# A change to a kernel

A Trainium2 kernel in raw Bass. Each change is traced through the code before it is run; then its result is given, and at the end why.

## The inputs

From the reference program:

~~~python
D_MODEL = 1024
BATCH = 1
SEQ = 256
DEPTH = 1
DEC_BATCH = 1
DEC_SEQ = 2048
PAST_LEN = 128
N_ATTN_HEADS = 4
QK_DIM = 64
V_DIM = 2 * QK_DIM
ATTN_WIDTH = N_ATTN_HEADS * V_DIM
QK_WIDTH = N_ATTN_HEADS * 2 * QK_DIM
N_FOURIER_GROUPS = 4
FOURIER_GROUP_DIM = 128
FOURIER_WIDTH = N_FOURIER_GROUPS * FOURIER_GROUP_DIM
MIX_WIDTH = ATTN_WIDTH + FOURIER_WIDTH
IN_WIDTH = 2 * QK_WIDTH + ATTN_WIDTH + FOURIER_WIDTH
D_FF = -(-8 * D_MODEL // (3 * 256)) * 256
ROPE_THETA = 10000.0
Q_BLOCK = 128
LN_EPS = 1e-5
ALPHA = (2 * DEPTH) ** 0.25
BETA = (8 * DEPTH) ** -0.25
N_MOD = 6
kernel_name = 'hymba_fnet_diffattn_deepnorm_encoder'
_drawn_inputs = setup_inputs
def setup_inputs(seed: int = 0) -> dict:
    key = jax.random.key(seed)
    ks = jax.random.split(key, 24)
    nrm = lambda k, shape, s: jax.random.normal(k, shape, jnp.float32) * s
    w_in = nrm(ks[4], (DEPTH, D_MODEL, IN_WIDTH), D_MODEL ** -0.5)
    v_scale = jnp.concatenate([jnp.ones((2 * QK_WIDTH,), jnp.float32),
                               jnp.full((ATTN_WIDTH,), BETA, jnp.float32),
                               jnp.ones((FOURIER_WIDTH,), jnp.float32)])
    w_in = w_in * v_scale
    return {
        'x_prompt': nrm(ks[0], (BATCH, SEQ, D_MODEL), 1.0),
        'x_sample': nrm(ks[1], (DEC_BATCH, DEC_SEQ, D_MODEL), 1.0),
        'c_prompt': nrm(ks[2], (BATCH, D_MODEL), 1.0),
        'c_sample': nrm(ks[3], (DEC_BATCH, D_MODEL), 1.0),
        'w_ada': nrm(ks[5], (DEPTH, D_MODEL, N_MOD * D_MODEL), 0.1 * D_MODEL ** -0.5),
        'b_ada': nrm(ks[6], (DEPTH, N_MOD * D_MODEL), 0.01),
        'w_in': w_in,
        'lambda_q1': nrm(ks[7], (DEPTH, QK_DIM), 0.1),
        'lambda_k1': nrm(ks[8], (DEPTH, QK_DIM), 0.1),
        'lambda_q2': nrm(ks[9], (DEPTH, QK_DIM), 0.1),
        'lambda_k2': nrm(ks[10], (DEPTH, QK_DIM), 0.1),
        'subln_g': 1.0 + nrm(ks[11], (DEPTH, V_DIM), 0.02),
        'w_fourier': nrm(ks[12], (DEPTH, N_FOURIER_GROUPS, FOURIER_GROUP_DIM, FOURIER_GROUP_DIM), FOURIER_GROUP_DIM ** -0.5),
        'w_out': nrm(ks[13], (DEPTH, MIX_WIDTH, D_MODEL), BETA * MIX_WIDTH ** -0.5),
        'ln1_g': 1.0 + nrm(ks[14], (DEPTH, D_MODEL), 0.02),
        'ln1_b': nrm(ks[15], (DEPTH, D_MODEL), 0.02),
        'w_gate': nrm(ks[16], (DEPTH, D_MODEL, D_FF), BETA * D_MODEL ** -0.5),
        'w_up': nrm(ks[17], (DEPTH, D_MODEL, D_FF), BETA * D_MODEL ** -0.5),
        'w_down': nrm(ks[18], (DEPTH, D_FF, D_MODEL), BETA * D_FF ** -0.5),
        'ln2_g': 1.0 + nrm(ks[19], (DEPTH, D_MODEL), 0.02),
        'ln2_b': nrm(ks[20], (DEPTH, D_MODEL), 0.02),
    }
def setup_inputs(seed=0):
    import zlib
    import numpy as np
    out = dict(_drawn_inputs(seed))
    spreads = {}
    factors = {'lambda_q1': 31.712,
     'lambda_k1': 49.64,
     'lambda_q2': 24.467,
     'lambda_k2': 38.392,
     'subln_g': 61.69,
     'ln1_g': 23.651,
     'ln1_b': 23.459,
     'ln2_g': 23.545,
     'ln2_b': 24.214,
     'w_gate': 4.852,
     'w_up': 4.733,
     'w_down': 4.731}
    for name, (base, spread) in spreads.items():
        noise = np.random.default_rng([zlib.crc32(name.encode()), seed]).standard_normal(out[name].shape)
        drawn = base * np.exp(spread * noise) if base else spread * noise
        out[name] = __import__('jax').numpy.asarray(drawn.astype(out[name].dtype))
    for name, factor in factors.items():
        out[name] = (out[name] * factor).astype(out[name].dtype)
    return out
~~~

## The kernel

This version passes the check below. Parts that the changes do not touch are left out, as marked.

~~~python
from contextlib import ExitStack
import math
import concourse.bass as bass
from concourse import mybir
F32 = mybir.dt.float32
F32R = mybir.dt.float32r
ALU = mybir.AluOpType
ACT = mybir.ActivationFunctionType
AX_X = mybir.AxisListType.X
P = 128
D = 1024
KD = D // P
PROMPT, SAMPLE = 256, 2048
PT, ST = PROMPT // P, SAMPLE // P
NT = PT + ST
# ... lines 16 to 21 left out
EPS = 1e-5
# ... lines 23 to 36 left out
    def sem(self, name):
        self.sems.append(self.nc.alloc_semaphore(f"{self.tag}_{name}"))
        return self.sems[-1]
# ... lines 40 to 68 left out
def project(nc, keep, x, cT, w_ada, b_ada, lam_in, mod_rows, w_in, w_hi, rope, qs_d, ks_d, v_d, up_d, fold_d, b0_d, mid_d, q_landed, k_first, stored):
    with ExitStack() as ctx:
# ... lines 71 to 77 left out
        stats, mv = s.sb("stats", [P, 2, 2, 6]), s.sb("mv", [P, 2, 4])
# ... lines 79 to 113 left out
        var_done, rstd_done, xn_done, tp_done = s.sem("var_done"), s.sem("rstd_done"), s.sem("xn_done"), s.sem("tp_done")
# ... lines 115 to 253 left out
        def _(act):
            def split_h(t):
# ... lines 256 to 258 left out
                nc.scalar.activation(h_hi[:, t % 2, :, :], h_raw[:], ACT.Copy).then_inc(hhi_done, 1)
            def split_qk(t):
# ... lines 261 to 263 left out
                nc.scalar.activation(qk_hi[:], qk_tp[:], ACT.Copy).then_inc(qkhi_done, 1)
            def split_w(n):
# ... lines 266 to 268 left out
                nc.scalar.activation(w_hi[:, k, at], place, ACT.Copy).then_inc(w_hi_done, 1)
# ... lines 270 to 274 left out
            nc.scalar.activation(h_hi[:, 0, 0:KD // 2, :], h_raw[:, 0:KD // 2, :], ACT.Copy).then_inc(hhi_half, 1)
            act.wait_ge(h_done, 1)
            nc.scalar.activation(h_hi[:, 0, KD // 2:, :], h_raw[:, KD // 2:, :], ACT.Copy).then_inc(hhi_done, 1)
            for n in range(10, SPLIT_AHEAD):
                split_w(n)
            for t in range(NT):
# ... lines 281 to 289 left out
                nc.scalar.activation(v_out[:], acc[:, 2, :], ACT.Copy).then_inc(v_done, 1)
# ... lines 291 to 295 left out
                nc.scalar.activation(u[:, t % 4, :], acc[:, 3, :], ACT.Copy).then_inc(u_done, 1)
        @block.gpsimd
        def _(pool):
            def rstd(t):
                pool.wait_ge(var_done, t + 1)
                nc.gpsimd.tensor_tensor(mv[:, t % 2, 3:4], mv[:, t % 2, 2:3], keep["minus_half"][:], ALU.pow).then_inc(rstd_done, 1)
# ... lines 302 to 436 left out
        def _(dve):
            half = QK // 2
            def norm(t):
# ... lines 440 to 444 left out
                nc.vector.bn_aggr(mv[:, slot, 0:2], stats[:, slot, :, :])
                dve.drain()
                nc.vector.tensor_scalar(mv[:, slot, 2:3], mv[:, slot, 1:2], EPS, None, ALU.add).then_inc(var_done, 1)
                dve.wait_ge(rstd_done, t + 1)
                nc.vector.tensor_scalar(x_in[:, slot, :], x_in[:, slot, :], mv[:, slot, 0:1], mv[:, slot, 3:4],
# ... lines 450 to 638 left out
def attention(nc, keep, w_hi, q_landed, k_first, left, qs_d, ks_d, v_d, att_d, ahead, up_d, tab_p, w_f, chan):
    with ExitStack() as ctx:
# ... lines 641 to 683 left out
        bound_done, var_done, zs_done = s.sem("bound_done"), s.sem("var_done"), s.sem("zs_done")
# ... lines 685 to 851 left out
        def _(act):
            def take(key):
                act.wait_ge(ring_full, place[key] + 1)
            def store_weights(C, item):
# ... lines 856 to 865 left out
                nc.scalar.activation(dst, src, ACT.Copy).then_inc(ring_read, 1)
            def exponential(N, mp, h):
# ... lines 868 to 873 left out
                if is_prompt(N):
                    act.wait_ge(bound_done, quad_of(N) - 1)
                    for i in range(4):
                        cols = slice(i * PROMPT, (i + 1) * PROMPT)
                        m = nc.scalar.activation(e[:, cols], sc[:, x % 3, cols], ACT.Exp, bias=bias[:, i:i + 1], scale=SC,
                                                 accum_out=total[:, quad_of(N) % 2, mp, i:i + 1])
                else:
                    m = nc.scalar.activation(e[:, h * HALF:(h + 1) * HALF], sc[:, x % 3, :], ACT.Exp, bias=bias[:, 0:1], scale=SC,
                                             accum_out=sums[:, N % 2, h, mp:mp + 1])
                m.then_inc(exp_done, 1)
            for N in range(LAST_STEP):
                C = N - 2
                for g in range(4):
                    for m in quads_with(turned_in, N) if g == 0 else ():
# ... lines 888 to 890 left out
                        nc.scalar.activation(o_sum[:, m % 2, :], o[:], ACT.Copy).then_inc(osum_done, 1)
                    for m in quads_with(turned_in, N) if g == 1 else ():
# ... lines 893 to 895 left out
                        nc.scalar.activation(y[:, m % 2, :, :], ring[:], ACT.Copy, scale=keep["lam_scale"][:, 0:1]).then_inc(ring_read, 1)
                    for m in quads_with(lambda m: turned_in(m) + 2, N) if g == 3 else ():
# ... lines 898 to 900 left out
                        nc.scalar.activation(f_raw[:, m % 2, :], ring[:], ACT.Copy, scale=keep["subln_g"][:, 0:1]).then_inc(ring_read, 1)
# ... lines 902 to 907 left out
        def _(pool):
            pool.wait_ge(ready, 1)
            def bounds(m):
                pool.wait_ge(ratio_done, last_of(m) + 1)
                if m >= 4:
                    pool.wait_ge(var_done, m - 3)
# ... lines 914 to 920 left out
            def squares(m):
                pool.wait_ge(ring_read, place["y", m] + 1)
                if m:
                    pool.wait_ge(var_done, m)
                nc.gpsimd.tensor_tensor(y2[:], y[:, m % 2], y[:, m % 2], ALU.mult).then_inc(y2_done, 1)
            def rescale(m):
                slot = m % 2
                pool.wait_ge(var_done, m + 1)
                nc.gpsimd.tensor_tensor(rstd[:, slot], var[:, slot], halves[:], ALU.pow)
# ... lines 930 to 956 left out
        def _(dve):
            projection_stored(dve)
            nc.vector.memset(halves[:], -0.5)
            nc.vector.memset(coef[:, 0, :], EPS)
# ... lines 961 to 1003 left out
            def variance(m):
# ... lines 1005 to 1019 left out
                nc.vector.tensor_scalar(var[:, slot], var[:, slot], 1e-30, None, ALU.max).then_inc(var_done, 1)
# ... lines 1021 to 1062 left out
def fourier_to_end(nc, keep, ahead, x, fold_d, b0_d, mid_d, up_d, tab_p, tab_s, signs, att_d, w_out, mod_rows, ln1_g, ln1_b, x1_d, h7_d,
                   a_d, dn7_d, out_d, w_gu, w_dn, ln2_g, ln2_b, y):
    with ExitStack() as ctx:
# ... lines 1066 to 1153 left out
        QUEUE = NT // 2
        UNITS = 3 * QUEUE
        STAGE = 7
        W_AT = ((14336, 15360, 16384), (23552, 24576, 25600), (18432, 19456, 26624), (28672, 7168, 8192),
                (29696, 30720, 31744), (33792, 34816, 11264), (12288, 13312, 21504))
        A_AT = (10240, 17408, 27648, 9216, 32768, 20480, 22528)
        W_FREE = ((0, 0, 0, 2), (0, 0, 0, 4), (2, 2, 1, 6), (2, 3, 3, 7), (4, 4, 4, 3), (5, 5, 6, 5), (7, 7, 7, 7))
        A_FREE = (0, 1, 2, 3, 5, 6, 7)
        PIECES = [(c, p, t) for c, ts in ((0, (0, 1, 2, 3)), (1, (0, 1, 2)), (2, (3,)), (2, (0, 1, 2))) for p in range(OPERANDS) for t in ts]
        stage = cut_plain(13824, 512, "i", i=STAGE)
        a_in = [plain[:, at + i * 512:at + (i + 1) * 512] for at in (0, 4096) for i in range(4)] + [ahead[:, i, :] for i in range(4)]
        SLOTS = len(a_in)
        SUM_PLACE = ((1, 1), (0, 1), (1, 0))
        outs = [cut_plain(at, 512, "c d", c=2, d=2) for at in (2048, 10240, 15360)]
        back = [cut_plain(at, D, "c", c=2) for at in (6144, 8192)]
        gate2 = plain[:, 12288:12288 + D]
        norm_g, norm_b = (plain[:, 13312 + i * D:13312 + (i + 1) * D] for i in range(2))
        mv = s.sb("mv", [P, 4, 7])
        stats2 = mv1
        raw_landed, io_landed, alt_landed = s.sem("raw_landed"), s.sem("io_landed"), s.sem("alt_landed")
        wsum_done = s.sem("wsum_done")
        whi_done, wlo_done = s.sem("whi_done"), s.sem("wlo_done")
        h_landed = [s.sem(f"h_landed{i}") for i in range(14)]
        hhi_done, hlo_pool, hlo_dve = s.sem("hhi_done"), s.sem("hlo_pool"), s.sem("hlo_dve")
        prod_done, x_done, silu_done = s.sem("prod_done"), s.sem("x_done"), s.sem("silu_done")
        part_taken = s.sem("part_taken")
        mult_done = s.sem("mult_done")
        a_stored = [s.sem("a_stored0"), s.sem("a_stored1")]
        dnt_landed, t_done, t_stored = s.sem("dnt_landed"), s.sem("t_done"), s.sem("t_stored")
        stage_landed = [s.sem(f"stage_landed{i}") for i in range(STAGE)]
        w2hi_done, w2lo_pool, w2lo_dve = s.sem("w2hi_done"), s.sem("w2lo_pool"), s.sem("w2lo_dve")
        asum_done, s_stored = s.sem("asum_done"), s.sem("s_stored")
        a2_landed = [s.sem(f"a2_landed{i}") for i in range(SLOTS)]
        a2hi_done, a2lo_done = s.sem("a2hi_done"), s.sem("a2lo_done")
        down_done, first_done, taken = s.sem("down_done"), s.sem("first_done"), s.sem("taken")
        back_landed = [s.sem("back_landed0"), s.sem("back_landed1")]
# ... lines 1190 to 1196 stand in the diff
                step(G // PARTS, G % PARTS, G)
        def place_of(F):
            return "io" if F == 2 else "alt" if F > 2 and F % 2 == 0 else "raw"
        def raw_rows(F, i):
            return {"io": io[:, i, :], "alt": alt[:, i, :], "raw": raw[:, i, :, :].rearrange("p h c -> p (h c)")}[place_of(F)]
        def raw_block(F, i, h):
            return raw_rows(F, i)[:, h * 512:(h + 1) * 512]
        def raw_ready(F):
            sem = {"io": io_landed, "alt": alt_landed, "raw": raw_landed}[place_of(F)]
            return sem, 32 * sum(place_of(f) == place_of(F) for f in range(F + 1))
        def sums_of(F):
            return (both, less) if F else (io[:, 0, :512], io[:, 0, 512:])
        def operand(F, j):
            both, less = sums_of(F)
            return (raw_block(F, 0, 0), less, raw_block(F, 1, 0), raw_block(F, 0, 1), raw_block(F, 1, 1), both, less)[j]
        def opens_next(b, part):
            return b < BLOCKS - 1 and part == PARTS - 2
        def closes(b, part):
            return b < BLOCKS - 1 and part == PARTS - 1
        END = PARTS * BLOCKS - 1
        def h_place(b, j):
            if b == 0:
                return j
            return ((7, 8), (5, 6))[b - 1][j] if j < 2 else h_place(b - 1, j - 2)
        def h_hi(b, j):
            return h_places[h_place(b, j)][0]
        def h_lo(b, j):
            return h_places[h_place(b, j)][1]
        def down_of(b, part):
            if b == 1 and part < PARTS - 3:
                return part
            return part + 6 if b == 2 and 2 <= part < 5 else None
        def chunk_of(b, j, q):
            return CHUNKS7 * b + PAIRS * j + q
        def on_vector(b, j):
            if b == 0:
# ... lines 1233 to 1323 left out
        def _(sp):
# ... lines 1325 to 1460 left out
                    sp.wait_ge(s_stored, 48 * (END + 1))
                k, n = FIRST_PAIR[c], pairs_in(u)
                sp.dma_start(a_in[r % SLOTS][:, 0:n * P], a_d[q, p, :, k:k + n, :].rearrange("p t z -> p (t z)")).then_inc(
                    a2_landed[r % SLOTS], 16)
            def store_out(u):
                c, q = divmod(u, QUEUE)
                sp.wait_ge(joined, 2 * (u + 1))
                sp.dma_start(out_d[c, q], outs[out_place(u)][:].rearrange("p c d z -> p (c d z)")).then_inc(stored_by(u)[0], 16)
            def load_back(u):
                c, q = divmod(u, QUEUE)
                if u < 2:
                    sp.wait_ge(wlo_done, OPERANDS * PHASES)
                    for i in range(2):
                        sp.wait_ge(a_stored[i], 64 * (END // 2 + 1 - i))
                        sp.wait_ge(x1_stored[i], 16 * NT // 2)
                    sp.wait_ge(s_stored, 48 * (END + 1))
                elif u < 2 * QUEUE + 2:
                    sp.wait_ge(joined, 2 * (u - 1))
                else:
                    sp.wait_ge(var_done, 2 * (u - 2 * QUEUE - 1))
                if c:
                    sp.wait_ge(*stored_by(u - QUEUE))
                    sp.dma_start(back[u % 2][:].rearrange("p c z -> p (c z)"), out_d[c - 1, q]).then_inc(back_landed[u % 2], 16)
                else:
                    for i in range(2):
                        sp.dma_start(back[u % 2][:, i, :], x1_d[FFN_ORDER[2 * q + i]]).then_inc(back_landed[u % 2], 16)
            def load_gate2(u):
                if u:
                    sp.wait_ge(joined, 2 * u)
                row = int(u % QUEUE != QUEUE - 1)
                sp.dma_start(gate2, mod_rows[row:row + 1, G2 * D:(G2 + 1) * D].to_broadcast([P, D])).then_inc(gate2_landed, 16)
            def rows_of_the_norm():
                for done in pieces_read():
                    sp.wait_ge(*done)
                sp.dma_start(norm_g, ln2_g.to_broadcast([P, D])).then_inc(row2_landed, 16)
                sp.dma_start(norm_b, ln2_b.to_broadcast([P, D])).then_inc(row2_landed, 16)
# ... lines 1497 to 1503 stand in the diff
            sp.dma_start(mid_raw, mid_d).then_inc(small_landed, 16)
            sp.dma_start(across_raw, signs[0:1, :]).then_inc(small_landed, 16)
            for i in range(2, CHUNKS):
                load_chunk(i)
                if i % 2 and i // 2 - 1 < KD:
                    load_wo(i // 2 - 1)
                if i == 8:
                    load_x(0)
                    load_gate(1)
                    sp.wait_ge(chan_done, 1)
                    sp.dma_start(norm1_b, ln1_b.to_broadcast([P, D])).then_inc(row1_landed, 16)
                if i == 12:
                    sp.wait_ge(chunk_used, PT + 1)
                    load_m(0)
                    load_m(1)
            sp.wait_ge(oplo_done, CHUNKS)
            sp.wait_ge(tablo_done, CHUNKS)
            sp.wait_ge(wo_lo_done, KD)
            load_gate(0)
            sp.dma_start(norm1_g, ln1_g.to_broadcast([P, D])).then_inc(row1_landed, 16)
            for r in range(NT - 1):
                if r == 10:
                    weights(0)
                if r + 2 < NT:
                    load_m(r + 2)
                if r == 16:
                    for c in (9, 10, 11, 12, 13, 4, 5):
                        hidden(0, c // PAIRS, c % PAIRS)
                if r + 1 < NT:
                    load_x(r + 1)
                if r == 15:
                    operands_stored(PT + TILES)
                    for c in range(4):
                        hidden(0, c // PAIRS, c % PAIRS)
                    weights(1)
                    for c in (6, 7, 8):
# ... lines 1540 to 1593 left out
            for u in range(UNITS):
                for r in range(SLOTS + OPERANDS * u, min(SLOTS + OPERANDS * (u + 1), OPERANDS * UNITS)):
# ... lines 1596 to 1600 left out
                if u + 1 < UNITS:
# ... lines 1602 to 1610 left out
            finish(UNITS - 2)
            finish(UNITS - 1)
            for i in range(3):
                sp.wait_ge(*stored_by(UNITS - 1 - i))
        @block.scalar
        def _(act):
            def split_chunk(i):
# ... lines 1618 to 1621 left out
                nc.scalar.activation(tab_hi[:, i % 2, :], tab_raw[i % 3], ACT.Copy).then_inc(tabhi_done, 1)
# ... lines 1623 to 1626 left out
                nc.scalar.activation(op_hi[:, i % 3, :], op_raw[i % 3], ACT.Copy).then_inc(ophi_done, 1)
            def split_wo(k):
                act.wait_ge(wo_landed[k % 2], 16 * (k // 2 + 1))
                nc.scalar.activation(wo_hi[:, k, :], wo_raw[:, k % 2, :], ACT.Copy).then_inc(wo_hi_done, 1)
            def split_sums(part):
# ... lines 1632 to 1634 left out
                for g in range(GROUPS):
                    nc.scalar.activation(sum_hi[:, g, :], bank[:, first_bank(part) + g, :], ACT.Copy).then_inc(shi_done, 1)
            def take_direct(part):
                for g in range(GROUPS):
# ... lines 1639 to 1641 left out
                    nc.scalar.activation(direct[:, g, :], bank[:, first_bank(part) + g, :], ACT.Copy).then_inc(direct_done, 1)
            def split_m(t):
# ... lines 1644 to 1648 left out
                nc.scalar.activation(m_hi[:, t % 2, HEADS:, :], f_of(t), ACT.Copy).then_inc(mhi_done, 1)
            def modulate(t):
# ... lines 1651 to 1655 left out
                for k in range(KD):
                    m = nc.scalar.activation(h2[:, t % 2, k, :], tp[:, k, :], ACT.Identity,
                                             bias=keep["mod"][:, 2 * KD + k, g:g + 1],
                                             scale=keep["mod"][:, 3 * KD + k, g:g + 1])
                m.then_inc(h2_done, 1)
            def moments1(t):
# ... lines 1662 to 1668 left out
                nc.scalar.activation(x1_n, rows, ACT.Copy, accum_out=at[:, 0:1])
                act.drain()
                nc.scalar.activation(at[:, 4:5], at[:, 0:1], ACT.Copy, scale=-1.0 / D)
# ... lines 1672 to 1674 left out
            def normalise1(t):
                act.wait_ge(rstd2_done, t + 1)
                nc.scalar.activation(x1_n[:], x1[:, t % 2, :], ACT.Identity, bias=mv1[:, 1, t % 2, 5:6],
                                     scale=mv1[:, 1, t % 2, 3:4]).then_inc(n2_done, 1)
            def split_w(F, j):
# ... lines 1680 to 1689 left out
                nc.scalar.activation(w_hi[:, j, :], operand(F, j), ACT.Copy).then_inc(whi_done, 1)
            def split_h(b, j):
# ... lines 1692 to 1703 left out
                for q in range(PAIRS):
                    act.wait_ge(*h_ready(b, PAIRS * j + q))
                    src = h_in(b, PAIRS * j + q).rearrange("p (k t) -> p k t", t=P)
                    nc.scalar.activation(h_hi(b, j)[:, :, q * P:(q + 1) * P], src, ACT.Copy).then_inc(hhi_done, 1)
            def copy_first(F, dst):
                act.wait_ge(prod_done, OPERANDS * F + 1)
                nc.scalar.activation(dst, part_bank(F, 0), ACT.Copy).then_inc(x_done, 1)
# ... lines 1711 to 1718 left out
                copy_first(2 * G, sils[G % 2][:, 0, 0, :])
            def silu(G, i, c):
                act.wait_ge(part_taken, (OPERANDS - 1) * 2 * G + 3 + A_ORDER.index((i, c)))
                tile = sils[G % 2][:, i, c, :]
                nc.scalar.activation(tile, tile, ACT.Silu).then_inc(silu_done, 1)
            def split_piece(m):
                c, p, t = PIECES[m]
                act.wait_ge(stage_landed[m % STAGE], 16 * (m // STAGE + 1))
                act.wait_ge(*piece_free(m))
                nc.scalar.activation(w2(p, t)[0], stage[:, m % STAGE, :], ACT.Copy).then_inc(w2hi_done, 1)
            def split_a2(u, p):
                act.wait_ge(*a2_ready(p, u))
                act.wait_ge(*a2_free(p, u))
                nc.scalar.activation(a2(p, u)[0], a2_raw(p, u), ACT.Copy).then_inc(a2hi_done, 1)
            def first_of_unit(u):
                act.wait_ge(down_done, OPERANDS * u + 1)
                if u < 2:
                    act.wait_ge(wlo_done, OPERANDS * PHASES)
                elif u < 2 * QUEUE + 2:
                    act.wait_ge(*stored_by(u - 2))
                elif u == 2 * QUEUE + 2:
                    for done in pieces_read():
                        act.wait_ge(*done)
                else:
                    act.wait_ge(*stored_by(u - 3))
                nc.scalar.activation(outs[out_place(u)][:, 0, 0, :], out_bank(OPERANDS * u), ACT.Copy).then_inc(first_done, 1)
            def moments(u, c):
                n = tile_number(u, c)
                tile, at, unused = out_row(u, c), mv[:, n % 4, :], back[u % 2][:, c, :]
                act.wait_ge(joined, 2 * (2 * QUEUE) + n + 1)
                nc.scalar.activation(unused, tile, ACT.Copy, accum_out=at[:, 0:1])
                act.drain()
                nc.scalar.activation(at[:, 4:5], at[:, 0:1], ACT.Copy, scale=-1.0 / D)
                act.drain()
                nc.scalar.activation(unused, tile, ACT.Square, bias=at[:, 4:5], accum_out=at[:, 1:2]).then_inc(var_done, 1)
            def normalise(u, c):
# ... lines 1755 to 1760 stand in the diff
                if i == 0:
                    act.wait_ge(chan_done, 1)
                    for tr in range(2):
                        nc.scalar.activation(chan_hi[:, tr, :], bank[:, 4 + tr, :], ACT.Copy).then_inc(chi_done, 1)
                if i == 1:
                    act.wait_ge(small_landed, 16 * 3)
                    nc.scalar.activation(across, across_raw, ACT.Copy).then_inc(signs_done, 1)
                    nc.scalar.activation(b0_hi, b0_raw, ACT.Copy).then_inc(b0hi_done, 1)
                    act.wait_ge(mid_summed, 1)
                    nc.scalar.activation(mid_hi[:], bank[:, 6, 0:2 * GROUPS].rearrange("p (g c) -> p g c", c=2), ACT.Copy).then_inc(midhi_done, 1)
                for part in (PROMPT_SET, 0, 1, 2):
                    if i == last_chunk(part) + 2:
                        split_sums(part)
                if i == last_chunk(PROMPT_SET) + 4:
                    for g in range(GROUPS):
                        act.wait_ge(mixed, g + 1)
                        nc.scalar.activation(f_p[:, g, :], bank[:, g, 0:PROMPT], ACT.Copy).then_inc(fp_done, 1)
                for part in (0, 2):
                    if i == last_chunk(part) + 4:
                        take_direct(part)
                if i % 2 and 0 <= i // 2 - 1 < KD:
                    split_wo(i // 2 - 1)
            split_m(0)
            split_m(1)
            split_sums(3)
            for t in range(1, NT - 1):
                if t + 1 < NT:
                    split_m(t + 1)
                for j in {14: (0, 1, 2, 3), 15: (4, 5, 6)}.get(t, ()):
                    split_w(0, j)
                if t == NT - 2:
                    split_h(0, 0)
                elif t >= 2:
                    modulate(t - 2)
                moments1(t - 1)
                if t == NT - 2:
# ... lines 1797 to 1842 left out
            for u in range(UNITS):
                c = pass_of(u)
                for j in range(OPERANDS):
                    if j == 0:
                        first_of_unit(u)
                    if u + 1 < UNITS:
# ... lines 1849 to 1859 left out
            for c in (1, 0):
                normalise(UNITS - 1, c)
        @block.gpsimd
        def _(pool):
# ... lines 1864 to 1875 left out
            def rstd1(t):
                pool.wait_ge(var1_done, t + 1)
                nc.gpsimd.tensor_tensor(mv1[:, 0, t % 2, 3:4], mv1[:, 0, t % 2, 2:3], keep["minus_half"][:],
                                        ALU.pow).then_inc(rstd1_done, 1)
            def rstd2(t):
                pool.wait_ge(var2_done, t + 1)
                nc.gpsimd.tensor_scalar(mv1[:, 1, t % 2, 2:3], mv1[:, 1, t % 2, 1:2], 1.0 / D, EPS, ALU.mult, ALU.add)
                pool.drain()
                nc.gpsimd.tensor_tensor(mv1[:, 1, t % 2, 3:4], mv1[:, 1, t % 2, 2:3], keep["minus_half"][:], ALU.pow)
# ... lines 1885 to 1892 left out
                if t >= 2:
                    pool.wait_ge(x1_stored[slot], 16 * (t // 2))
                    pool.wait_ge(n2_done, t - 1)
                nc.gpsimd.tensor_tensor(x1[:, slot, :], res[slot], norm1_g, ALU.mult)
                pool.drain()
                nc.gpsimd.tensor_tensor(x1[:, slot, :], x1[:, slot, :], norm1_b, ALU.add).then_inc(x1_done, 1)
            def split_w(F, j):
                pool.wait_ge(whi_done, OPERANDS * F + j + 1)
                nc.gpsimd.tensor_tensor(w_lo[:, j, :], operand(F, j), w_hi[:, j, :].bitcast(F32), ALU.subtract).then_inc(wlo_done, 1)
            def split_h(b, j):
                for q in range(PAIRS):
                    if q in on_vector(b, j):
                        continue
                    r = chunk_of(b, j, q)
                    pool.wait_ge(hhi_done, r + 1)
                    src = h_in(b, PAIRS * j + q).rearrange("p (k t) -> p k t", t=P)
                    cols = slice(q * P, (q + 1) * P)
                    nc.gpsimd.tensor_tensor(h_lo(b, j)[:, :, cols], src, h_hi(b, j)[:, :, cols].bitcast(F32), ALU.subtract).then_inc(hlo_pool, 1)
            def split_piece(m):
                c, p, t = PIECES[m]
                pool.wait_ge(w2hi_done, m + 1)
                hi, lo = w2(p, t)
                nc.gpsimd.tensor_tensor(lo, stage[:, m % STAGE, :], hi.bitcast(F32), ALU.subtract).then_inc(w2lo_pool, 1)
            def split_a2(u, p):
                pool.wait_ge(a2hi_done, OPERANDS * u + p + 1)
                hi, lo = a2(p, u)
                nc.gpsimd.tensor_tensor(lo, a2_raw(p, u), hi.bitcast(F32), ALU.subtract).then_inc(a2lo_done, 1)
            def rstd(u, c):
                n = tile_number(u, c)
                at = mv[:, n % 4, :]
                pool.wait_ge(var_done, n + 1)
                nc.gpsimd.tensor_scalar(at[:, 2:3], at[:, 1:2], 1.0 / D, EPS, ALU.mult, ALU.add)
                pool.drain()
                nc.gpsimd.tensor_tensor(at[:, 3:4], at[:, 2:3], at[:, 6:7], ALU.pow)
                pool.drain()
                nc.gpsimd.tensor_tensor(at[:, 5:6], at[:, 4:5], at[:, 3:4], ALU.mult).then_inc(rstd_done, 1)
# ... lines 1929 to 1940 stand in the diff
                tile = out_row(u, c)
                nc.gpsimd.tensor_tensor(tile, tile, norm_g, ALU.mult)
                pool.drain()
                nc.gpsimd.tensor_tensor(tile, tile, norm_b, ALU.add).then_inc(y_pool, 1)
            nc.gpsimd.memset(mv[:, :, 6], -0.5)
            for i in range(CHUNKS):
                split_table(i)
                if i % 2 and 0 <= i // 2 - 1 < KD:
                    split_wo(i // 2 - 1)
            split_m(0)
            split_m(1)
            for t in range(NT - 1):
                if 2 <= t + 1 < NT:
                    split_m(t + 1)
                for j in {14: (0, 1, 2, 3), 15: (4, 5, 6)}.get(t, ()):
                    split_w(0, j)
                if t == NT - 2:
                    split_h(0, 0)
                rstd1(t)
                if t:
                    rstd2(t - 1)
                if t < NT - 2:
                    scale_and_shift(t)
            for j in (1, 2, 3, 4):
                split_h(0, j)
            rstd1(NT - 1)
            split_h(0, 5)
            split_h(0, 6)
            def step(b, part, G):
                F = 2 * G
                for j in range(OPERANDS):
                    split_w(F + 1, j)
                    if G == 0 and j == 5:
                        rstd2(NT - 2)
                for j in range(OPERANDS):
                    if G < END:
                        split_w(F + 2, j)
                    else:
                        for m in pieces_of(0, j, (0, 1, 2, 3)):
                            if not piece_on_vector(m):
                                split_piece(m)
                        split_a2(0, j)
                    if closes(b, part) and j < OPERANDS - 2:
                        split_h(b + 1, j + 2)
                    if G == 0 and j == 4:
                        rstd2(NT - 1)
                if opens_next(b, part):
                    split_h(b + 1, 0)
                    split_h(b + 1, 1)
            parts(step)
            for u in range(UNITS):
                c = pass_of(u)
                for j in range(OPERANDS):
                    if u + 1 < UNITS:
                        split_a2(u + 1, j)
                    if c < 2 and u % QUEUE == QUEUE - 1:
                        split_piece(piece_at(c + 1, j, 2))
                    if u == QUEUE + 1 + j:
# ... lines 1999 to 2005 stand in the diff
        def _(pe):
            def sums(i):
                part, k = chunk_place(i)
                base = first_bank(part)
                if k == 0:
                    if part == 0:
                        pe.wait_ge(clo_done, 2)
                    if part == 1:
                        pe.wait_ge(fp_done, GROUPS)
                    if part == 2:
                        pe.wait_ge(direct_done, GROUPS)
                    if part == 3:
                        pe.wait_ge(combined, 1)
                pe.wait_ge(tablo_done, i + 1)
                pe.wait_ge(oplo_done, i + 1)
                for g in range(GROUPS):
                    if part == 0 and k == 0 and g >= 2:
                        pe.wait_ge((midlo_done, mid_out)[g - 2], 1)
                    rows = slice(g * P, (g + 1) * P)
                    dst = bank[:, base + g, :]
                    stop = k == (PT - 1 if part == PROMPT_SET else 3)
                    nc.tensor.matmul(dst, op_hi[:, i % 3, rows], tab_hi[:, i % 2, :], start=(k == 0), stop=False)
                    nc.tensor.matmul(dst, op_hi[:, i % 3, rows], tab_lo[:, i % 2, :], start=False, stop=False)
                    if part == 0 and k == 0:
                        if g == 0:
                            pe.wait_ge(signs_done, 1)
                            pe.wait_ge(b0lo_done, 1)
                        nc.tensor.matmul(dst, b0_hi[:, rows], across, start=False, stop=False)
                        nc.tensor.matmul(dst, b0_lo[:, rows], across, start=False, stop=False)
                    m = nc.tensor.matmul(dst, op_lo[:, i % 3, rows], tab_hi[:, i % 2, :], start=False, stop=stop)
                m.then_inc(chunk_used, 1)
            def channels(dst, tr, g, hi, lo, start, stop):
                rows = slice(g * P, (g + 1) * P)
                nc.tensor.matmul(dst, chan_hi[:, tr, rows], hi, start=start, stop=False)
                nc.tensor.matmul(dst, chan_hi[:, tr, rows], lo, start=False, stop=False)
                return nc.tensor.matmul(dst, chan_lo[:, tr, rows], hi, start=False, stop=stop)
# ... lines 2042 to 2162 left out
            for u in range(UNITS):
                unit(u)
        @block.vector
        def _(dve):
# ... lines 2167 to 2203 left out
            def variance1(slot, src):
# ... lines 2205 to 2207 left out
                nc.vector.bn_aggr(mv1[:, 0, slot, 0:2], stats1[:])
                dve.drain()
                nc.vector.tensor_scalar(mv1[:, 0, slot, 2:3], mv1[:, 0, slot, 1:2], EPS, None, ALU.add).then_inc(var1_done, 1)
# ... lines 2211 to 2327 left out
                    dve.wait_ge(first_done, u + 1)
                dve.wait_ge(down_done, OPERANDS * u + p + 1)
                if p == 5:
                    nc.vector.tensor_tensor(c22, c22, src, ALU.add)
                dst, first = ((c12, c11), (c22, c12), (c11, c11), (c21, c22), (c12, c12), (c12, c12))[p - 1]
                nc.vector.tensor_tensor(dst, first, src, ALU.add).then_inc(taken, 1)
                dve.drain()
            def join(u, c):
                if c:
                    dve.wait_ge(*back_ready(u))
                    dve.wait_ge(*gate2_ready(u))
                tile = out_row(u, c)
                nc.vector.tensor_tensor(tile, tile, gate2, ALU.mult)
                dve.drain()
                if pass_of(u):
                    nc.vector.tensor_tensor(tile, tile, back[u % 2][:, c, :], ALU.add).then_inc(joined, 1)
                else:
                    nc.vector.scalar_tensor_tensor(tile, back[u % 2][:, c, :], ALPHA, tile, ALU.mult, ALU.add).then_inc(joined, 1)
            def shift(u, c):
                dve.wait_ge(normed, tile_number(u, c) + 1)
                dve.wait_ge(row2_landed, 32)
                tile = out_row(u, c)
                nc.vector.tensor_tensor(tile, tile, norm_g, ALU.mult)
                dve.drain()
                nc.vector.tensor_tensor(tile, tile, norm_b, ALU.add).then_inc(y_done, 1)
            def join_half(u, c, d):
                if (c, d) == (0, 0):
                    dve.wait_ge(*back_ready(u))
                    dve.wait_ge(*gate2_ready(u))
                half = outs[out_place(u)][:, c, d, :]
                cols = slice(d * 512, (d + 1) * 512)
                nc.vector.tensor_tensor(half, half, gate2[:, cols], ALU.mult)
                dve.drain()
                nc.vector.tensor_tensor(half, half, back[u % 2][:, c, cols], ALU.add).then_inc(joined, 1)
                dve.drain()
                nc.vector.bn_stats(stats2[:, c, d, :], half)
# ... lines 2364 to 2370 stand in the diff
                    for tr in range(2):
                        dve.wait_ge(chi_done, tr + 1)
                        nc.vector.tensor_tensor(chan_lo[:, tr, :], bank[:, 4 + tr, :], chan_hi[:, tr, :].bitcast(F32),
                                                ALU.subtract).then_inc(clo_done, 1)
                if i == 1:
                    dve.wait_ge(b0hi_done, 1)
                    nc.vector.tensor_tensor(b0_lo, b0_raw, b0_hi.bitcast(F32), ALU.subtract).then_inc(b0lo_done, 1)
                    dve.wait_ge(midhi_done, 1)
                    nc.vector.tensor_tensor(mid_lo[:], bank[:, 6, 0:2 * GROUPS].rearrange("p (g c) -> p g c", c=2),
                                            mid_hi[:].bitcast(F32), ALU.subtract).then_inc(midlo_done, 1)
                for part in (PROMPT_SET, 0, 1, 2):
                    if i == last_chunk(part) + 2:
                        split_sums(part)
                if i == 2:
                    dve.wait_ge(mid_mixed, 1)
                    nc.vector.tensor_copy(f_all[:, 0, :, 1, 0], bank[:, 7, 0:2 * GROUPS:2]).then_inc(mid_out, 1)
                if i == last_chunk(1) + 4:
                    combine(0)
            split_sums(3)
            combine(1)
            for t in range(NT - 2):
                if t >= 4 and t % 2 == 0:
                    operands(t - 4)
                residual1(t)
                if t == 14:
                    last_sum_w(0)
                normalise1(t)
                if t == 12:
                    dve.wait_ge(mlo_done, PT + 12)
                    sums_w(0)
            residual1(NT - 2)
            split_h(0, 0)
            dve.wait_ge(mlo_done, NT)
            sums_w(1)
            normalise1(NT - 2)
            operands(NT - 6)
# ... lines 2407 to 2452 left out
                multiply(G, 0)
                if 0 < G < END:
                    last_sum_w(F + 2)
                take_c21(F + 1, up)
                if G == 0:
                    sums_w(2)
                multiply(G, 1)
                if G == 1:
                    operands(NT - 2)
                beside(2)
                take_c22(F + 1, up)
                if G == 0:
                    last_sum_w(2)
                multiply(G, 2)
                beside(3)
                take_c12(F + 1, up)
                multiply(G, 3)
                sums_a(G)
                beside(4)
                if G == 0:
                    operands(NT - 4)
                if G == END:
                    beside(5)
                    beside(6)
                if opens_next(b, part):
                    split_h(b + 1, 0)
                    split_h(b + 1, 1)
            parts(step)
            for u in range(UNITS):
                c = pass_of(u)
                for j in range(OPERANDS):
                    if j:
                        take_product(u, j)
                    if c < 2 and u % QUEUE == QUEUE - 1:
                        for m in pieces_of(c + 1, j, (0, 1)):
                            split_piece(m)
# ... lines 2489 to 2495 stand in the diff
                            join_half(u, 1, 1)
                            variance(u, 1)
                        if j == 6:
                            join_half(u, 0, 1)
                            variance(u, 0)
                    else:
                        if u > 2 * QUEUE + 1 and j == 0:
                            shift(u - 2, 0)
                        if u > 2 * QUEUE and j == 4:
                            shift(u - 1, 1)
                        if j > 4:
                            join(u, 6 - j)
                    if u == UNITS - 1 and j == 0:
                        shift(u - 2, 0)
            for c in (1, 0):
                shift(UNITS - 1, c)
def layer(nc, a):
    def scratch(name, shape, dt=F32):
        return nc.dram_tensor(name, shape, dt, kind="Internal").ap()
    mod_rows = scratch("scr_mod_rows", [2, MOD])
    qs_d, ks_d = (scratch("scr_" + n, [HEADS, 2, MAPS, QK, NT * P]) for n in ("qs_d", "ks_d"))
    v_d = scratch("scr_v_d", [NT, P, 512])
    up_d = scratch("scr_up_d", [PT, P, 512])
    fold_d = scratch("scr_fold_d", [4, 4, P, 512])
    b0_d = scratch("scr_b0_d", [1, 512])
    mid_d = scratch("scr_mid_d", [P, 512])
    att_d = scratch("scr_att_d", [2, HEADS, P, NT * P])
    x1_d = scratch("scr_x1_d", [NT, P, D])
    a_d = scratch("scr_a_d", [NT // 2, OPERANDS, P, FT // 2, P])
    dn7_d = scratch("scr_dn7_d", [FT // 2, 4, P, 512])
    out_d = scratch("scr_out_d", [2, NT // 2, P, 2 * D])
    h7_d = scratch("scr_h7_d", [NT // BLOCK_TILES, OPERANDS, BLOCK_TILES // 2, P, 512])
    with ExitStack() as ctx:
        s = Scope(nc, ctx, "keep")
        keep = {
            "ident": s.sb("ident", [P, P]), "ones": s.sb("ones", [P, P]), "minus_half": s.sb("minus_half", [P, 1]),
# ... lines 2532 to 2556 left out
def constants():
# ... lines 2558 to 2567 left out
    scale = (SAMPLE * P) ** -0.5
    tab_s = np.zeros((4, SAMPLE // 4, SAMPLE // 4), np.float32)
    for par in range(2):
        turn = 2 * np.pi * (np.outer(j, 2 * j + par) % SAMPLE) / SAMPLE
        tab_s[2 * par], tab_s[2 * par + 1] = np.cos(turn) * scale, np.sin(turn) * scale
    tab_s[3, 0] = (1 - 2 * (j % 2)) * scale
    signs = np.stack([1 - 2 * (j % 2), 1 - 2 * (j // 2 % 2)]).astype(np.float32) * np.float32(scale)
# ... lines 2575 to 2611 left out
~~~

## The check

Each version is built for the chip and then run in the instruction-level simulator with its race detector on. The run must end, and the outputs must be finite and agree with the reference within bounds. A version can fail by a data race, a semaphore race, a deadlock, NaN or inf, wrong values, a read of memory that it has not written, or a refusal by the build. The simulator fills memory that was never written with NaN and refuses most reads of bytes that still belong to an earlier tile.

## Change 1, to the kernel above

~~~diff
--- before.py
+++ after.py
@@ -1190,7 +1190,7 @@
         out_stored = [s.sem(f"out_stored{i}") for i in range(3)]
         row2_landed, gate2_landed = s.sem("row2_landed"), s.sem("gate2_landed")
         joined, var_done, rstd_done, normed = s.sem("final_done"), s.sem("var_done"), s.sem("rstd_done"), s.sem("normed")
-        y_done, y_pool = s.sem("y_done"), s.sem("y_pool")
+        y_done, y_pool, last_var = s.sem("y_done"), s.sem("y_pool"), s.sem("last_var")
         block = ctx.enter_context(nc.Block())
         def parts(step, first=0):
             for G in range(first, BLOCKS * PARTS):
@@ -1497,7 +1497,7 @@
             def finish(u):
                 for c in (1, 0):
                     n = tile_number(u, c)
-                    sp.wait_ge(*((y_pool, 1) if n == NT - 3 else (y_done, n + (n < NT - 3))))
+                    sp.wait_ge(*((y_pool, n - NT + 5) if NT - 5 < n < NT - 2 else (y_done, n + 1 if n < NT - 4 else n - 1)))
                     sp.dma_start(y[FFN_ORDER[2 * (u - 2 * QUEUE) + c]], out_row(u, c)).then_inc(stored_by(u)[0], 16)
             load_chunk(1)
             sp.dma_start(b0_raw, b0_d).then_inc(small_landed, 16)
@@ -1755,6 +1755,9 @@
                 n = tile_number(u, c)
                 tile, at = out_row(u, c), mv[:, n % 4, :]
                 act.wait_ge(rstd_done, n + 1)
+                if u == UNITS - 1:
+                    nc.scalar.activation(at[:, 5:6], at[:, 4:5], ACT.Copy, scale=at[:, 3:4])
+                    act.drain()
                 nc.scalar.activation(tile, tile, ACT.Identity, bias=at[:, 5:6], scale=at[:, 3:4]).then_inc(normed, 1)
             for i in range(CHUNKS):
                 split_chunk(i)
@@ -1929,12 +1932,8 @@
             def last_rstd(u, c):
                 n = tile_number(u, c)
                 at = mv[:, n % 4, :]
-                pool.wait_ge(var_done, n + 1)
-                nc.gpsimd.tensor_scalar(at[:, 2:3], at[:, 1:2], EPS, None, ALU.add)
-                pool.drain()
-                nc.gpsimd.tensor_tensor(at[:, 3:4], at[:, 2:3], at[:, 6:7], ALU.pow)
-                pool.drain()
-                nc.gpsimd.tensor_scalar(at[:, 5:6], at[:, 0:1], at[:, 3:4], -1.0, ALU.mult, ALU.mult).then_inc(rstd_done, 1)
+                pool.wait_ge(last_var, n - NT + 3)
+                nc.gpsimd.tensor_tensor(at[:, 3:4], at[:, 2:3], at[:, 6:7], ALU.pow).then_inc(rstd_done, 1)
             def scale_and_shift2(u, c):
                 pool.wait_ge(normed, tile_number(u, c) + 1)
                 pool.wait_ge(row2_landed, 32)
@@ -1999,7 +1998,8 @@
                         split_piece(piece_at(2, j, 3))
                     if u > 2 * QUEUE and j in (1, 2):
                         rstd(u - 1, 2 - j)
-            scale_and_shift2(UNITS - 2, 0)
+            for c in (1, 0):
+                scale_and_shift2(UNITS - 2, c)
             for c in (1, 0):
                 last_rstd(UNITS - 1, c)
         @block.tensor
@@ -2364,7 +2364,11 @@
             def variance(u, c):
                 n = tile_number(u, c)
                 dve.drain()
-                nc.vector.bn_aggr(mv[:, n % 4, 0:2], stats2[:, c, :, :]).then_inc(var_done, 1)
+                at = mv[:, n % 4, :]
+                nc.vector.bn_aggr(at[:, 0:2], stats2[:, c, :, :])
+                dve.drain()
+                nc.vector.tensor_scalar(at[:, 2:3], at[:, 1:2], EPS, None, ALU.add)
+                nc.vector.tensor_scalar(at[:, 4:5], at[:, 0:1], -1.0, None, ALU.mult).then_inc(last_var, 1)
             for i in range(CHUNKS):
                 split_op(i)
                 if i == 0:
@@ -2489,7 +2493,6 @@
                     if u == UNITS - 1:
                         if j == 3:
                             join_half(u, 0, 0)
-                            shift(u - 1, 1)
                         if j == 4:
                             join_half(u, 1, 0)
                         if j == 5:
~~~

### Trace

1. Hunks in order.
 - Semaphores: a new name, `last_var`.
 - `finish`: new thresholds on `y_pool` and `y_done`.
 - `normalise`: for u = UNITS-1, one extra ACT Copy into `at[:, 5:6]`, then a drain.
 - `last_rstd`: waits on `last_var`, and only the `pow` remains.
 - Pool tail: `scale_and_shift2` runs for c = 1 and c = 0 of unit UNITS-2.
 - `variance`: `bn_aggr`, a drain, then two `tensor_scalar` into columns 2 and 4; it increments `last_var` in place of `var_done`.
 - DVE loop: `shift(u - 1, 1)` is removed from the last unit.

2. Numbers. NT = 16 + 2 = 18, QUEUE = 9, UNITS = 27. The last pass is u = 18..26. `tile_number` is left out. Its use fits n = 2(u-18) + (1-c): the loops go c = 1, then 0, and the old special case n = NT-3 = 15 was the Pool tile (25, 0). So u = 24 gives 12 and 13, u = 25 gives 14 and 15, and u = 26 gives 16 and 17. The slots n % 4 are 0, 1, 2, 3, 0, 1.

3. `finish` against its producers. `shift(u - 1, 1)` at j = 4 for u = 19..25 covers n = 0, 2, .., 12. `shift(u - 2, 0)` at j = 0 for u = 20..26 covers n = 1, .., 13. They alternate: u = 19 j 4 gives n = 0, u = 20 j 0 gives n = 1, and u = 26 j 0 gives n = 13. That is 14 increments of `y_done` in rising n. The tail `shift(UNITS - 1, c)` adds the 15th for n = 16 and the 16th for n = 17.
 - The waits: n < 14 asks n + 1, so n = 13 asks 14. n = 16 asks 15 and n = 17 asks 16.
 - 13 < n < 16 asks `y_pool` n - 13, so 1 for n = 14 and 2 for n = 15. The Pool loop goes c = 1 first, so its first increment belongs to n = 14.
 Every threshold names the right tile, and each of the two semaphores has one incrementing engine.

4. Could `last_var` be off by one? `variance(u, 1)` runs at j = 5 and `variance(u, 0)` at j = 6, giving 1 and 2. `pool.wait_ge(last_var, n - NT + 3)` is 16 - 15 = 1 and 17 - 15 = 2. These agree.

5. Does anything still need the two lost increments of `var_done`? The printed waits in this section are `rstd`, at n + 1 for n ≤ 15 (at most 16), and `load_back`, at 2(u - 19) (at most 14 for u = 26). ACT's `moments` supplies 16, since u = 18..25 gives two each; the last unit's statistics come from `bn_stats`. Lines 1596 to 1610 are left out, and no claim is made for them.

6. Inside `variance`. `dve.drain()` precedes `bn_aggr`, which covers the last `bn_stats` into `stats2`. The new drain covers `at[:, 0:2]` before both readers. The two `tensor_scalar` write separate columns (2 and 4) and read separate columns (1 and 0), so neither depends on the other. The increment rides on the second only; does it cover column 2? The Trainium skill, on VectorE, says that the next Vector op does not start until the pipe empties and, on TensorE's page, that DVE is strict FIFO. Only a held-free early start weakens the first statement, and in FIFO order the later op of equal [P, 1] size still ends last. The Pool read of `at[:, 2:3]` is therefore behind its write.

7. New DVE writes to columns 2 and 4: does an earlier tile still use those slots? Slot 0 held n = 12. Its users are `moments(24, 1)`, Pool `rstd(24, 1)` and ACT `normalise(24, 1)`. DVE's `shift(24, 1)` at u = 25, j = 4 waited for `normed` ≥ 13, which follows `rstd_done` 13 and hence all three. Slot 1 held n = 13, and `shift(24, 0)` at u = 26, j = 0 waited for `normed` ≥ 14. Both come before j = 5. Slots 2 and 3 belong to n = 14 and 15, which the removed shift had touched only through `normed`. No overlap remains.

8. New ACT instruction. It reads `at[:, 4:5]` (DVE) and `at[:, 3:4]` (Pool). The chain is the DVE increment of `last_var`, the Pool wait, the Pool increment of `rstd_done` at n + 1 = 17 or 18, then the ACT wait. Pool's earlier increments for n = 0..15 total 16, so the count is exact. It writes column 5, whose former writer for this slot, `rstd` of n = 12 or 13, precedes that tile's `normalise` on ACT itself. The value is (-mean)·rstd, the product formerly made on Pool. The drain stands before the Identity that takes column 5 as its bias. The operands are SBUF [P, 1] pointers, and the skill's ScalarE page allows a per-partition scale.

9. Pool `pow`: column 2 is mean-square deviation plus EPS, and column 6 is set by Pool's own `memset(mv[:, :, 6], -0.5)` for all four slots. `bn_aggr`'s second output is already the variance, so omitting 1/D is right, as in the removed lines.

10. Moving tile n = 14 to Pool. `scale_and_shift2` waits for `normed` 15 and for `row2_landed` 32, then does the mult, a drain, and the add with `y_pool`. The tile is `out_row(25, 1)`, and nothing on DVE touches it after its join, which `moments` awaited through `joined`. Only `finish(25)` reads it, after `y_pool` 1.

11. Does this close a wait cycle? Pool now stops for `normed` 15, then 16, then `last_var`. `normalise(25, ·)` needs `rstd_done` 15 and 16, issued by Pool in the u = 26 loop at j = 1 and 2, before the tail. Pool already waited for `normed` 16 there, and `normed` rises in n, so 15 adds no later dependence. DVE loses a wait at j = 3 and so can only go earlier. `last_var` needs DVE's u = 26 work, and nothing printed makes that wait on Pool's tail.

12. The removed `shift` also stood between DVE instructions. After `join_half(u, 0, 0)` comes `take_product(26, 4)`, which writes c21 from c22. `join_half` changed c11, which p = 4, 5 and 6 do not read. `take_product` ends with a drain, so j = 4's `join_half(u, 1, 0)` reads settled data. The buffer `back[0]` was released by `var_done` 14 in `load_back(26)`, not by that shift.

13. One extra semaphore: the names printed for this section number about 75 against the skill's 256, though the full count is left out. No SBUF grows.

14. Weighing: counts, slots, drains and cross-engine chains all agree. The riskiest new access is DVE's write of columns 2 and 4 in slots 0 and 1, closed by `dve.wait_ge(normed, tile_number(u, c) + 1)` in the two shifts of unit 24. The remaining doubt lies in left-out waits on `var_done` or `y_done`. The forecast is a pass.

Verdict before the run: it passes the check (chance of passing: 90 in 100).

### Result

The version passed the check. It also gave the right result on a Trainium2 chip.

## Why change 1 passed

A near version failed with a semaphore race:

~~~text
SemaphoreRace: DVE (I-32819) increments semaphore 228:tail_var_done from 16 to 17 and is not ordered after Pool (I-18154)'s wait for it >= 15, which can be met by Activation (I-16298) (incremented it to 15) and also by this update: on hardware the wait may pass after either.
~~~

From that version to this one:

~~~diff
--- before.py
+++ after.py
@@ -1191,5 +1191,5 @@
         row2_landed, gate2_landed = s.sem("row2_landed"), s.sem("gate2_landed")
         joined, var_done, rstd_done, normed = s.sem("final_done"), s.sem("var_done"), s.sem("rstd_done"), s.sem("normed")
-        y_done, y_pool = s.sem("y_done"), s.sem("y_pool")
+        y_done, y_pool, last_var = s.sem("y_done"), s.sem("y_pool"), s.sem("last_var")
         block = ctx.enter_context(nc.Block())
         def parts(step, first=0):
@@ -1933,5 +1933,5 @@
                 n = tile_number(u, c)
                 at = mv[:, n % 4, :]
-                pool.wait_ge(var_done, n + 1)
+                pool.wait_ge(last_var, n - NT + 3)
                 nc.gpsimd.tensor_tensor(at[:, 3:4], at[:, 2:3], at[:, 6:7], ALU.pow).then_inc(rstd_done, 1)
             def scale_and_shift2(u, c):
@@ -2369,5 +2369,5 @@
                 dve.drain()
                 nc.vector.tensor_scalar(at[:, 2:3], at[:, 1:2], EPS, None, ALU.add)
-                nc.vector.tensor_scalar(at[:, 4:5], at[:, 0:1], -1.0, None, ALU.mult).then_inc(var_done, 1)
+                nc.vector.tensor_scalar(at[:, 4:5], at[:, 0:1], -1.0, None, ALU.mult).then_inc(last_var, 1)
             for i in range(CHUNKS):
                 split_op(i)
~~~

The easiest place to break was the semaphore that announces the last unit's statistics. `moments` on Activation raises `var_done` to 16 for tiles 0 to 15, and Pool's `rstd` waits on it at `n + 1`. The passing kernel's `variance` also raised `var_done`, from DVE. There, likely, `shift(u - 1, 1)` at `j == 3` of the last unit gave the order: it waits for `normed` 15, which follows Pool's wait for 15 through `rstd_done`. This change removes that shift.

The near version kept `.then_inc(var_done, 1)` on DVE. Its message names the pair: DVE's increment from 16 to 17 is not ordered after Pool's wait for >= 15, which Activation's increment or DVE's can meet. That count fits `rstd` of tile 14; a DVE increment arriving early could let Pool read moments not yet written.

Here `.then_inc(last_var, 1)` and `pool.wait_ge(last_var, n - NT + 3)` give the last unit a semaphore of its own. Of the printed lines only `variance` on DVE increments it, to 1 and 2, and Pool waits for 1 and 2. `var_done` is left with Activation's 16 increments. The rule, that a wait must not be open to an increment from another engine that is ordered neither after the wait nor after the increments the wait counted, fits the message.

The trace in hindsight. Steps 4 and 5 decided it: `last_var` counts 1 and 2, and `var_done` needs no more than Activation's 16.

The reasons are incomplete. Step 5 asks only whether a wait loses its increments, not why DVE may no longer share `var_done`. Step 11 notes that DVE "loses a wait at j = 3" and does not see that this wait ordered DVE's old increments behind Pool. Step 14 names the column writes as the riskiest access.

Step 2 inferred `tile_number` and step 5 left open the lines not printed; the pass shows no fault from either in the simulator, and the chip gave the right result in its run. Step 6's claim that the later op "still ends last" is an argument.

To carry over. When a change removes a wait that held one engine behind another, check each semaphore both engines increment: an increment that the wait had ordered may now meet an older wait, unless it is still ordered after that wait or after the increments the wait counted, or has a semaphore of its own.
